# Conditioned transformer block with mLSTM, Fourier and pooling mixers, feed-forward

A Trainium2 kernel in raw Bass, and a series of changes to it. Each change is traced through the code, then its result is given.

The kernel processes 1152 tokens as nine chunks of 128, with most dense work in three groups of 384 columns. The DMA queues stream weight tiles, ScalarE and VectorE split each tile of `w_stream` into a high and a low part, and PE forms each of their products from three matmuls into PSUM banks that ScalarE or VectorE evacuate. The mixer stage projects to scratch in DRAM, and the `ml` functions then run the recurrence over the chunks in both directions `d`, with double-indexed buffers such as `inter[:, d]`. Each engine has its own program, and counted semaphores order every hand-over, for example `s_t`, `s_int`, `s_iev` and `s_num` within one step `x = i * 2 + d`. SBUF is divided among stage stacks, so later stages take over the bytes of earlier ones.

## The inputs

The reference program's inputs, by name, type and shape:

~~~text
x_prompt: float32 [1, 128, 1024]
x_sample: float32 [1, 1024, 1024]
state_C: float32 [1, 1, 2, 4, 128, 128]
state_n: float32 [1, 1, 2, 4, 128]
state_m: float32 [1, 1, 2, 4]
c: float32 [1, 1024]
c_ctx: float32 [1024]
w_ada: float32 [1, 1024, 6144]
b_ada: float32 [1, 6144]
norm_g: float32 [1, 4, 1024]
w_in: float32 [1, 1024, 5648]
b_gate: float32 [1, 2, 2, 4]
w_proj_f: float32 [1, 256, 1024]
w_pool: float32 [1, 4, 64, 64]
pool_scale: float32 [1, 256]
w_proj_p: float32 [1, 256, 1024]
w_proj_m: float32 [1, 512, 1024]
w_out: float32 [1, 1024, 1024]
w_ffn_in: float32 [1, 1024, 5632]
w_ffn_out: float32 [1, 2816, 1024]
~~~

## The kernel

This version passes the check below. Parts that the changes do not touch are left out, as marked.

~~~python
from contextlib import ExitStack
import concourse.bass as bass
import numpy as np
from concourse import mybir
F32 = mybir.dt.float32
F32R = mybir.dt.float32r
ACT = mybir.ActivationFunctionType
ALU = mybir.AluOpType
AX = mybir.AxisListType
P = 128
D = 1024
KT = D // P
LAT, CTX = 1024, 128
T = LAT + CTX
NT = T // P
GW = 384
NG = T // GW
GRID_W = 64
FW = 256
GD = 64
MW = 512
H, DH = 4, 128
NGC = 16
DFF = 2816
FT = DFF // P
WINDOWS = (2, 4, 8, 16)
EPS = 1e-6
RAW, SPL = 4, 4
NEG = -1e30
NJ = NT * H
C1 = DH + 1
Z1_UNITS = (2 * FW + 3 * MW) // P
O_COL = 2 * FW + 3 * MW
GATE_COL = O_COL + MW
MERGE_COL = GATE_COL + NGC
Z2_UNITS = (MW + 3 * D) // P
U_Z1, U_ZG, U_Z2 = 0, Z1_UNITS, Z1_UNITS + 1
U_F = U_Z2 + Z2_UNITS
F_UNITS = 2 * (LAT // P) + 1
U_E = U_F + F_UNITS
E_UNITS = 2 * KT
U_FF = U_E + NG * E_UNITS
FO_K = (8, 7, 7)
FF_UNITS = 2 * FT + len(FO_K) * KT
U_END = U_FF + NG * FF_UNITS
V_C, V_CTX, V_BADA, V_NORM, V_PSC, V_ROWS = 0, 8, 16, 64, 96, 98
CB = {}
# ... lines 48 to 52 left out
CB_W = _at
# ... lines 54 to 95 left out
GD_ABS, GD_LF, GD_AL, GD_SCAN, GD_MCOPY, GD_MTOK = 3, 5, 9, 13, 15, 16
GD_G = GD_MTOK + 1 + 3 + 4 * (NT - 1) + 2 + 2 + 2
GD_LOGS = GD_G + 6
GD_END = GD_LOGS + 1
def build(nc, x_prompt, x_sample, state_C, state_n, state_m, vectors, w_ada, w_stream, b_gate, w_pool,
          k_base, k_cst, k_dft, y_prompt, y_sample, new_C, new_n, new_m):
    z_dram = nc.dram_tensor("z_scratch", (Z1_UNITS + Z2_UNITS, P, T), F32).ap()
    mix_dram = nc.dram_tensor("mix_scratch", (KT, P, T), F32).ap()
    kv_dram = nc.dram_tensor("kv_scratch", (NT, P, 2 * MW), F32).ap()
    g_dram = nc.dram_tensor("g_scratch", (2 * NT, H * P), F32).ap()
    h_dram = nc.dram_tensor("h_scratch", (2 * NT, P, MW), F32).ap()
    with ExitStack() as top:
        def sb(stack, name, shape, dt=F32):
            return stack.enter_context(nc.sbuf_tensor(name, shape, dt))
        def sem(name):
            return top.enter_context(nc.semaphore(name))
        bank = [top.enter_context(nc.psum_tensor(f"bank{i}", [P, 512], F32)) for i in range(8)]
# ... lines 113 to 117 left out
        ident, ones = base[:, 0:P], base[:, P:2 * P]
        vec = sb(top, "vec", [P, V_ROWS])
        silu_c = sb(top, "silu_c", [P, KT, 2])
        mod = sb(top, "mod", [P, 48, 2])
        A1 = sb(top, "A1", [P, KT, 2])
        A2 = sb(top, "A2", [P, KT, 2])
        G1 = sb(top, "G1", [P, KT, 2])
        G2 = sb(top, "G2", [P, KT, 2])
        eps = sb(top, "eps", [P, 1])
        acc = sb(top, "acc", [P, GW])
        rstd = sb(top, "rstd", [P, GW])
        s1 = ExitStack()
        cst = sb(s1, "cst", [P, CB_W])
        K = {n: cst[:, s] for n, s in CB.items()}
        gz = sb(s1, "gz", [P, T])
        s1h = ExitStack()
        h_hi = sb(s1h, "h_hi", [P, KT, T], F32R)
        h_lo = sb(s1h, "h_lo", [P, KT, T], F32R)
        s1a = ExitStack()
# ... lines 137 to 162 left out
        kt_sb = sb(s2, "kt_sb", [P, 2, MW])
        v_sb = sb(s2, "v_sb", [P, 2, H, C1])
        g_sb = sb(s2, "g_sb", [P, 2, H, P])
        lw = sb(s2, "lw", [P, 2, H, P])
        ew = sb(s2, "ew", [P, 2, H, P])
        inter = sb(s2, "inter", [P, 2, H, C1])
        wv = sb(s2, "wv", [P, 2, H, C1])
        num = sb(s2, "num", [P, 2, H, C1])
        den = sb(s2, "den", [P, 2, H])
        sdec_now = sb(s2, "sdec_now", [P, 2, H])
        h_out = sb(s2, "h_out", [P, 2, H, DH])
        st_lat = sb(s2, "st_lat", [P, 2, H, C1])
        st_ctx = sb(s2, "st_ctx", [P, 2, H, C1])
        bg = sb(s2, "bg", [P, NGC])
        sm = sb(s2, "sm", [P, 2, H])
        gts = sb(s2, "gts", [P, NT, NGC])
        def gate(name):
            return sb(s2, name, [P, 2, NT, H])
        lf, absf, lse, cum, al, mtok, mprev, mnew, gneg, em, sdec, wst, carry, blast, mlast = (
# ... lines 182 to 236 left out
        s_wp0 = sem("w_pool_zeroed")
        s_gl, s_gp, s_gd, s_ga, s_gst = (sem(n) for n in ("gate_inputs_landed", "gate_pe", "gate_dve", "gate_act",
                                                          "g_rows_stored"))
        s_ld = [sem(f"chunk_landed{i}") for i in range(2)]
        s_st0 = sem("state_landed")
        s_qk, s_int, s_iev, s_t, s_e, s_p, s_wv, s_intra, s_kvm, s_num, s_den, s_hd, s_cup = (
            sem(n) for n in ("scores_ready", "inter_ready", "inter_evacuated", "logw_ready", "expw_ready",
                             "probs_ready", "wv_ready", "intra_ready", "kv_ready", "num_ready", "den_chain",
                             "h_ready", "state_updated"))
        s_sn = sem("decays_ready")
        s_hst = [sem(f"h_stored{i}") for i in range(2)]
        s_hl = [sem(f"h_landed{i}") for i in range(2)]
        s_hs, s_ht, s_ho = sem("h_summed"), sem("h_transposed"), sem("h_gated")
        s_host = [sem(f"hm_stored{i}") for i in range(2)]
        s_new = sem("new_state_stored")
        s_mx = [sem(f"mx_landed{i}") for i in range(2)]
        s_mxh, s_mxl = sem("mx_high"), sem("mx_low")
        s_mg = [sem(f"merge_landed{i}") for i in range(2)]
        s_ym, s_ya, s_yh, s_yl = (sem(n) for n in ("branches_gated", "y_summed", "y_high", "y_low"))
# ... lines 256 to 260 left out
        ORDER = [("SQ", "h0"), ("ST", "h0"), ("HN", "h0"), ("SQ", "h1"), ("ST", "h1"), ("HN", "h1"), ("SQ", "h2"),
# ... lines 262 to 278 left out
        def wait_applied(eng, n):
            s, w = apply_order[n - 1]
            if s == "HN":
                eng.wait_ge(s_nl, KT * (number[s, w] + 1))
            else:
                eng.wait_ge(s_app, number[s, w] + 1)
        def wait_x(eng, which):
            eng.wait_ge(s_app, number["X", which] + 1)
        def wait_tmp(eng, m):
            for (stage, w), at in tmp_at.items():
                if at <= m - 4 < at + KT:
                    n = KT * number[stage, w] + m - 4 - at + 1
                    eng.wait_ge(s_accs if stage == "SQ" else s_nl, n)
        def halves(g):
            return [(0, GW, 0)] if g < NG - 1 else [(0, LAT - g * GW, 0), (LAT - g * GW, GW, 1)]
        def source(which):
            g = int(which[1])
            return y2[:, :, :] if which[0] in "yo" else xT[:, :, g * GW:(g + 1) * GW]
        def tmp_of(which):
            return tmp1 if which[0] == "h" else tmp3
        def wait_source(eng, which):
# ... lines 300 to 302 left out
            elif kind == "y":
                eng.wait_ge(s_e2e, KT * (g + 1))
            elif kind == "o":
                eng.wait_ge(s_foe, KT * (g + 1))
            else:
                wait_x(eng, f"y{g}")
        def mm3(pe, out, a_hi, a_lo, b_hi, b_lo, start, stop):
            pe.matmul(out, a_hi, b_hi, start=start, stop=False)
            pe.matmul(out, a_hi, b_lo, start=False, stop=False)
            return pe.matmul(out, a_lo, b_hi, start=False, stop=stop)
        def b3(ap, n):
            return ap.unsqueeze(1).broadcast_to((ap.shape[0], n, ap.shape[1]))
        def last(ap, n):
            return ap.unsqueeze(len(ap.shape)).broadcast_to(tuple(ap.shape) + (n,))
        def ktile(k):
            return slice(k * P, (k + 1) * P)
        def e_unit(g, c):
            return U_E + E_UNITS * g + c
        def f_unit(g, c):
            return U_FF + FF_UNITS * g + c
        def slot_count(n, n0):
            if isinstance(n, int):
                return 16 * (n // RAW + 1)
            return (n - n0) * (16 // RAW) + 16 * (n0 // RAW + 1)
        def chunk(i, d):
            if isinstance(i, int) and i == NT - 1:
                return i
            return i if d == 0 else i * -1 + (NT - 2)
        def gcol(a, d, c, h):
            return a[:, d, :, h][:, c:c + 1] if isinstance(c, int) else a[:, d, :, h][:, bass.ds(c, 1)]
        def grow(a, d, c):
            return a[:, d, c] if isinstance(c, int) else a[:, d, bass.ds(c, 1), :].rearrange("p a h -> p (a h)")
        def dft_place(ab, e):
            if e < 8:
                cs, j, lh = e // 4, e // 2 % 2, e % 2
                return ab[:, cs, j, 512 * lh:512 * lh + 512], bank[2 * j + lh][:, :]
            cs, j = e // 2 % 2, e % 2
# ... lines 340 to 342 left out
        def _(sp):
# ... lines 344 to 346 left out
            def load_ada(j, slot, first):
                if not first:
                    sp.wait_ge(s_adam, j - 1)
                sp.dma_start(ada[:, slot], w_ada[bass.ds(j, 1)].rearrange("a p n -> (a p) n")).then_inc(s_ada[slot], 16)
            load_ada(0, 0, True)
            load_ada(1, 1, True)
# ... lines 353 to 381 left out
        def _(pe):
            def unit_ready(n):
                pe.wait_ge(s_wlo, n + 1)
            def W(slot, k):
                return w_hi[:, slot, ktile(k)], w_lo[:, slot, ktile(k)]
# ... lines 387 to 410 left out
            def stat(which):
                q = number["ST", which]
                pe.wait_ge(s_accs, KT * (q + 1))
                if which == "h0":
                    pe.wait_ge(s_const, 32)
                if q:
                    pe.wait_ge(s_sd, q)
                pe.matmul(bank[7][:, 0:GW], ones, acc[:, :], start=True, stop=True).then_inc(s_st, 1)
# ... lines 419 to 429 left out
            def z_units(n0, count, first):
# ... lines 431 to 433 left out
                with pe.Fori(1 if first else 0, count // 4) as i:
                    for u in range(4):
                        z_unit(i * 4 + n0 + u, n0 + u, (n0 + u) % SPL, False)
            def t_pair(i, us, first):
                for u in us:
                    pe.wait_ge(s_zt[u], i * 32 + 32)
# ... lines 440 to 446 left out
            def mixers():
# ... lines 448 to 451 left out
                for i in range(2 * (LAT // P)):
# ... lines 453 to 455 left out
                    if i == 0:
                        pe.wait_ge(s_tdve, 3 * NT)
                        pe.wait_ge(s_zev, 3 * (Z1_UNITS + 1 + Z2_UNITS))
                    if i == LAT // P:
                        pe.wait_ge(s_flo, 4)
# ... lines 461 to 543 left out
            def ml(i, d, st, first):
                x = i * 2 + d
                pe.wait_ge(s_ld[d], i * 80 + 80)
                if not (first and d == 0):
                    pe.wait_ge(s_num, x)
                    pe.wait_ge(s_cup, x)
                for h in range(H):
                    m = pe.matmul(bank[4][:, ktile(h)], k_sb[:, d, h, :], q_sb[:, d, h, :], start=True, stop=True)
                m.then_inc(s_qk, 1)
                for h in range(H):
                    m = pe.matmul(bank[5 + h // 2][:, C1 * (h % 2):C1 * (h % 2 + 1)], q_sb[:, d, h, :],
                                  st[:, d, h, :], start=True, stop=True)
                m.then_inc(s_int, 1)
                pe.wait_ge(s_p, x + 1)
                for h in range(H):
                    m = pe.matmul(bank[7 if h < 2 else 4][:, C1 * (h % 2):C1 * (h % 2 + 1)], ew[:, d, h, :],
                                  v_sb[:, d, h, :], start=True, stop=True)
                m.then_inc(s_intra, 1)
                pe.wait_ge(s_wv, x + 1)
                pe.wait_ge(s_iev, x + 1)
                for h in range(H):
                    m = pe.matmul(bank[5 + h // 2][:, C1 * (h % 2):C1 * (h % 2 + 1)], kt_sb[:, d, ktile(h)],
                                  wv[:, d, h, :], start=True, stop=True)
                m.then_inc(s_kvm, 1)
            def mlstm():
                pe.wait_ge(s_gd, GD_END)
                pe.wait_ge(s_st0, 64)
                pe.wait_ge(s_set, 3)
                for d in range(2):
                    ml(0, d, st_lat, True)
                with pe.Fori(1, NT - 1) as i:
                    for d in range(2):
                        ml(i, d, st_lat, False)
                for d in range(2):
                    ml(NT - 1, d, st_ctx, False)
                pe.wait_ge(s_num, 2 * NT)
                pe.wait_ge(s_cup, 2 * NT)
                def hm(i, us, first):
                    for u in us:
                        pe.wait_ge(s_hs, i * 2 + u + 1)
                        if not first:
                            pe.wait_ge(s_ho, i * 2 + u - 1)
                        for h in range(H):
                            m = pe.transpose(bank[4 + u][:, ktile(h)], hs[:, u, ktile(h)], ident)
                        m.then_inc(s_ht, 1)
                hm(0, (0, 1), True)
                with pe.Fori(1, 4) as i:
                    hm(i, (0, 1), False)
                hm(4, (0,), False)
# ... lines 593 to 613 left out
            def e2(g):
# ... lines 615 to 617 left out
                for c in range(KT):
                    n = U_E + g * E_UNITS + KT + c
                    unit_ready(n)
                    if g or c >= 2:
                        pe.wait_ge(s_e2e, KT * g + c - 1)
                    for k in range(KT):
                        wh, wl = W(n % SPL, k)
# ... lines 625 to 627 left out
            def fi(g):
# ... lines 629 to 632 left out
                def turn(i, first):
                    for u in range(4):
                        unit_ready(i * 4 + (n0 + u))
                        if not (first and g == 0):
                            if u % 2 == 0:
                                pe.wait_ge(s_sa, i * 2 + (FT * g + u // 2 - 1))
                            else:
                                pe.wait_ge(s_ff, i * 2 + (FT * g + u // 2 - 1))
                        for k in range(KT):
                            wh, wl = W((n0 + u) % SPL, k)
# ... lines 643 to 648 left out
            def fo(g):
                pe.wait_ge(s_fl, FT * (g + 1))
                n0 = U_FF + g * FF_UNITS + 2 * FT
                def turn(i, first):
# ... lines 653 to 671 left out
                    if g or x >= 2:
                        pe.wait_ge(s_oe, 6 * g + x - 1)
                    for k in range(4):
                        m = pe.transpose(bank[6 + half][:, ktile(k)], y2[:, 4 * half + k, ktile(t)], ident)
                    m.then_inc(s_ot, 1)
            pe.wait_ge(s_vecc, 1)
            for stage, w in ORDER:
                if stage == "ST":
                    turned = sum(s == "OT" for s, _ in ORDER[:ORDER.index((stage, w))])
                    projected = sum(s == "E2" for s, _ in ORDER[:ORDER.index((stage, w))])
                    if projected:
                        pe.wait_ge(s_e2e, KT * projected)
                    if turned:
                        pe.wait_ge(s_oe, 6 * turned)
                    stat(w)
                elif stage == "MIX":
                    pe.wait_ge(s_nl, KT * NG)
                    z_units(0, Z1_UNITS, True)
                    z_unit(U_ZG, U_ZG, U_ZG % SPL, False)
                    z_units(U_Z2, Z2_UNITS, False)
                    mixers()
# ... lines 693 to 705 left out
        def _(act):
            def split(n, n0):
                slot = n0 % RAW
                act.wait_ge(s_raw[slot], slot_count(n, n0))
                if not (isinstance(n, int) and n < SPL):
                    act.wait_ge(s_unit, n - SPL + 1)
                act.copy(w_hi[:, slot], raw[:, slot]).then_inc(s_whi, 1)
            def silu_vectors():
                act.wait_ge(s_vecc, 1)
# ... lines 715 to 722 left out
                    if m >= 4:
                        wait_tmp(act, m)
                    act.activation(tmp[:, m % 4], src[:, j], ACT.Square).then_inc(s_sq, 1)
            def stat(which):
                q = number["ST", which]
                act.wait_ge(s_st, q + 1)
                if q:
                    wait_applied(act, q)
                else:
                    act.wait_ge(s_set, 1)
                act.activation(rstd[:, :], bank[7][:, 0:GW], ACT.Sqrt, bias=eps[:, 0:1], scale=1.0 / D).then_inc(s_sd, 1)
            def hn(which):
                q, m0, tmp, g = number["HN", which], tmp_at["HN", which], tmp_of(which), int(which[1])
                first = which[0] == "h"
                scale, shift = (A1, mod[:, 0:8]) if first else (A2, mod[:, 24:32])
                if which == "h0":
                    act.wait_ge(s_mod, 1)
                if not first and g:
                    act.wait_ge(s_unit, f_unit(g - 1, 2 * FT))
                if which == "x0":
                    act.wait_ge(s_host[0], 80)
                    act.wait_ge(s_host[1], 64)
                nf = KT * q + sum(len(halves(int(w[1]))) * KT - KT for w in [w for s, w in ORDER if s == "HN"][:q])
                for j in range(KT):
                    t = tmp[:, (m0 + j) % 4]
                    act.wait_ge(s_nx, KT * q + j + 1)
                    for a, b, col in halves(g):
                        act.activation(t[:, a:b], t[:, a:b], ACT.Identity, bias=shift[:, j, col:col + 1],
                                       scale=scale[:, j, col:col + 1]).then_inc(s_nf, 1)
                        nf += 1
                    act.wait_ge(s_nf, nf)
                    out = h_hi[:, j, g * GW:(g + 1) * GW] if first else h2_hi[:, j]
                    act.copy(out, t).then_inc(s_nh, 1)
            def z_turn(i, n0, z0, us, func, first, scale=1.0):
                for u in us:
                    n = i * 4 + (n0 + u)
                    split(n + 2, n0 + u + 2)
                    for b in range(NG):
                        if b == NG - 1:
                            act.wait_ge(s_unit, n + 1)
                        else:
                            act.wait_ge(s_zmm, i * 8 + (2 * (n0 + u) + b + 1))
                        if b == 0 and not (first and z0 + u < 2):
                            act.wait_ge(s_zst[u % 2], i * 32 + 16 * ((z0 + u) // 2))
                        act.activation(z_st[:, u % 2, b * GW:(b + 1) * GW], bank[(3 * (n0 + u) + b) % 4][:, 0:GW],
                                       func, scale=scale).then_inc(s_zev, 1)
            def project():
                z_turn(0, 0, 0, range(4), ACT.Copy, True)
                z_turn(1, 0, 0, range(4), ACT.Copy, False)
                z_turn(2, 0, 0, range(4), ACT.Copy, False, scale=DH ** -0.5)
                z_turn(3, 0, 0, range(4), ACT.Copy, False)
                split(U_ZG + 2, U_ZG + 2)
                for b in range(NG):
                    if b == NG - 1:
                        act.wait_ge(s_unit, U_ZG + 1)
                    else:
                        act.wait_ge(s_zmm, 2 * U_ZG + b + 1)
                    act.copy(gz[:, b * GW:(b + 1) * GW], bank[(3 * U_ZG + b) % 4][:, 0:GW]).then_inc(s_zev, 1)
                with act.Fori(0, Z2_UNITS // 4) as i:
                    z_turn(i, U_Z2, Z1_UNITS, range(4), ACT.Sigmoid, False)
            def t_tile(i, u, first):
# ... lines 784 to 787 left out
                if not first:
                    act.wait_ge(s_kvst[u], i * 16)
                act.copy(kv_st[:, u, 0:MW], bank[5][:, :]).then_inc(s_tact, 1)
            def mixers():
                t_tile(0, 0, True)
# ... lines 793 to 796 left out
                t_tile(4, 0, False)
                act.copy(cb_hi[:].rearrange("p a c -> p (a c)"), K["cb"]).then_inc(s_cbh, 1)
                for i in range(F_UNITS):
                    n = U_F + i
# ... lines 801 to 804 left out
                    if i in (7, 15, 16):
                        for e in range({7: 0, 15: 4, 16: 8}[i], {7: 4, 15: 8, 16: 12}[i]):
# ... lines 807 to 810 left out
                            out, ps = dft_place(ab_hi, e)
                            act.copy(out, ps).then_inc(s_fhi, 1)
                for x in range(6):
                    act.wait_ge(s_cmm, x + 1)
                    if x >= 2:
                        act.wait_ge(s_mst[x % 2], 16 * (x // 2))
                    act.copy(m_st[:, x % 2], bank[4 + x % 2][:, 0:GW]).then_inc(s_mev, 1)
                for g in range(NG):
                    act.wait_ge(s_pmm, g + 1)
                    if g:
                        act.wait_ge(s_cmm, 6 + 2 * g)
                    act.copy(pT[:, 0], bank[4][:, 0:GW]).then_inc(s_pa, 1)
                    for j in range(2):
                        x = 6 + 2 * g + j
                        act.wait_ge(s_cmm, x + 1)
                        act.wait_ge(s_mst[x % 2], 16 * (x // 2))
                        act.activation(m_st[:, x % 2], bank[6 + j][:, 0:GW], ACT.Copy,
                                       scale=vec[:, V_PSC + j:V_PSC + j + 1]).then_inc(s_mev, 1)
                act.wait_ge(s_gd, GD_ABS)
                flat = "p d c h -> p (d c h)"
                act.activation(lse[:].rearrange(flat), absf[:].rearrange(flat), ACT.Exp, scale=-1.0).then_inc(s_ga, 1)
                act.wait_ge(s_ga, 1)
                act.activation(lse[:].rearrange(flat), lse[:].rearrange(flat), ACT.Ln, bias=1.0).then_inc(s_ga, 1)
# ... lines 834 to 843 left out
                    ml(NT - 1, d, False)
            def ml(i, d, first):
                x = i * 2 + d
                c = chunk(i, d)
                act.wait_ge(s_t, x + 1)
                if not first:
                    act.wait_ge(s_intra, x - 1)
                act.activation(ew[:, d].rearrange("p h t -> p (h t)"), lw[:, d].rearrange("p h t -> p (h t)"),
                               ACT.Exp).then_inc(s_e, 1)
                act.copy(sdec_now[:, d], grow(sdec, d, c)).then_inc(s_sn, 1)
                act.wait_ge(s_sn, x + 1)
                act.wait_ge(s_int, x + 1)
                if not first:
                    act.wait_ge(s_num, x - 1)
                for h in range(H):
                    m = act.activation(inter[:, d, h, :], bank[5 + h // 2][:, C1 * (h % 2):C1 * (h % 2 + 1)],
                                       ACT.Copy, scale=sdec_now[:, d, h:h + 1])
                m.then_inc(s_iev, 1)
            def mx(g):
                for k in range(KT):
                    x = KT * g + k
                    act.wait_ge(s_mx[k % 2], 16 * (x // 2 + 1))
                    if g:
                        act.wait_ge(s_unit, e_unit(g - 1, KT))
                    act.copy(mx_hi[:, k], mx_in[:, k % 2]).then_inc(s_mxh, 1)
            def e1(g):
                if g:
# ... lines 871 to 877 left out
            def yhigh(g, c):
                act.wait_ge(s_ya, 2 * (KT * g + c + 1))
                act.copy(yy_hi[:, c], ya[:, c % 2, 0]).then_inc(s_yh, 1)
            def e2(g):
                if g:
                    wait_x(act, f"y{g - 1}")
                for c in range(KT):
                    n = U_E + g * E_UNITS + KT + c
                    split(n + 2, n + 2)
                    act.wait_ge(s_unit, n + 1)
                    act.copy(y2[:, c], bank[6 + c % 2][:, 0:GW]).then_inc(s_e2e, 1)
            def fi(g):
                n0 = U_FF + g * FF_UNITS
                if g:
                    act.wait_ge(s_unit, f_unit(g, 0))
                def high(j, slot):
                    act.wait_ge(s_ff, j + FT * g + 1)
                    act.copy(f_hi[:, bass.ds(j, 1), :].rearrange("p a n -> p (a n)"), ff[:, slot]).then_inc(s_fh, 1)
                def turn(i, first):
                    for u in range(4):
# ... lines 898 to 902 left out
                        if not (first and g == 0):
                            act.wait_ge(s_ff, i * 2 + (FT * g + p - 1))
                        act.activation(sa[:, p], bank[2 * p][:, 0:GW], ACT.Silu).then_inc(s_sa, 1)
                        if not (first and p == 0):
# ... lines 907 to 911 left out
            def fo(g):
# ... lines 913 to 917 left out
                def turn(i):
                    for c in range(4):
# ... lines 920 to 923 left out
                        act.wait_ge(s_unit, n0 + 12 * i + 3 * (c + 1))
                        act.copy(y2[:, i * 4 + c], bank[4 + c % 2][:, 0:GW]).then_inc(s_foe, 1)
                turn(0)
                turn(1)
            def ot(g):
                for x in range(6):
# ... lines 930 to 932 left out
                    if xx >= 2:
                        act.wait_ge(s_ost[half], 16 * (xx // 2))
                    act.copy(o_st[:, half], bank[6 + half][:, :]).then_inc(s_oe, 1)
            silu_vectors()
            split(0, 0)
# ... lines 938 to 946 left out
        def _(dve):
            def split(n, n0):
                slot = n0 % RAW
                dve.wait_ge(s_whi, n + 1)
                dve.tensor_tensor(w_lo[:, slot], raw[:, slot], w_hi[:, slot].bitcast(F32),
                                  ALU.subtract).then_inc(s_wlo, 1)
            def x_evac(i, us, first):
                for u in us:
                    for half in range(2):
# ... lines 956 to 969 left out
                def link(m):
                    n[0] += 1
                    m.then_inc(s_modc, 1)
# ... lines 973 to 975 left out
                def gain(i):
                    return last(vec[:, V_NORM + 8 * i:V_NORM + 8 * (i + 1)], 2)
# ... lines 978 to 996 left out
            def stat(which):
                q = number["ST", which]
                dve.wait_ge(s_sd, q + 1)
                dve.reciprocal(rstd[:, :], rstd[:, :]).then_inc(s_rs, 1)
                dve.wait_ge(s_rs, q + 1)
            def hn(which):
                q, m0, tmp, g = number["HN", which], tmp_at["HN", which], tmp_of(which), int(which[1])
                src = source(which)
                first = which[0] == "h"
                for j in range(KT + 2):
                    if j < KT:
                        if m0 + j >= 4:
                            wait_tmp(dve, m0 + j)
                        dve.tensor_tensor(tmp[:, (m0 + j) % 4], src[:, j], rstd[:, :], ALU.mult).then_inc(s_nx, 1)
                    if j >= 2:
                        jj = j - 2
                        dve.wait_ge(s_nh, KT * q + jj + 1)
                        hi, lo = (h_hi, h_lo) if first else (h2_hi, h2_lo)
                        r = slice(g * GW, (g + 1) * GW) if first else slice(0, GW)
                        m = dve.tensor_tensor(lo[:, jj, r], tmp[:, (m0 + jj) % 4], hi[:, jj, r].bitcast(F32),
                                              ALU.subtract)
                        m.then_inc(s_nl, 1)
            xs = [0]
            def xstage(which):
# ... lines 1021 to 1024 left out
                G = G1 if which[0] == "y" else G2
# ... lines 1026 to 1031 left out
            def project():
                with dve.Fori(0, Z1_UNITS // 4) as i:
                    for u in range(4):
                        split(i * 4 + (u + 2), u + 2)
                split(U_ZG + 2, U_ZG + 2)
                with dve.Fori(0, Z2_UNITS // 4) as i:
                    for u in range(4):
                        split(i * 4 + (U_Z2 + u + 2), U_Z2 + u + 2)
# ... lines 1040 to 1078 left out
            def gates():
# ... lines 1080 to 1090 left out
                def col(d, kind):
                    return gts[:, :, 8 * d + 4 * kind:8 * d + 4 * kind + 4]
# ... lines 1093 to 1120 left out
                NL = NT - 1
# ... lines 1122 to 1148 left out
            def ml(i, d, st, first, base_den):
                x = i * 2 + d
                c = chunk(i, d)
                mask = K["mask_b"] if d else K["mask_f"]
                dve.wait_ge(s_ld[d], i * 80 + 80)
                for h in range(H):
                    m = dve.scalar_tensor_tensor(lw[:, d, h], g_sb[:, d, h], gcol(al, d, c, h), mask, ALU.add,
                                                 ALU.min)
                m.then_inc(s_t, 1)
                if not first:
                    dve.wait_ge(s_kvm, x - 1)
                dve.tensor_tensor(wv[:, d], v_sb[:, d], last(grow(wst, d, c), C1), ALU.mult).then_inc(s_wv, 1)
                dve.wait_ge(s_e, x + 1)
                dve.wait_ge(s_qk, x + 1)
                dve.tensor_tensor(ew[:, d].rearrange("p h t -> p (h t)"), ew[:, d].rearrange("p h t -> p (h t)"),
                                  bank[4][:, :], ALU.mult).then_inc(s_p, 1)
                dve.wait_ge(s_iev, x + 1)
                dve.wait_ge(s_intra, x + 1)
                for hh in range(2):
                    r = slice(2 * hh, 2 * hh + 2)
                    m = dve.tensor_tensor(num[:, d, r].rearrange("p h e -> p (h e)"),
                                          inter[:, d, r].rearrange("p h e -> p (h e)"),
                                          bank[7 if hh == 0 else 4][:, 0:2 * C1], ALU.add)
                m.then_inc(s_num, 1)
                dve.wait_ge(s_num, x + 1)
                dd = num[:, d, :, DH]
                dve.scalar_tensor_tensor(den[:, d], dd, -1.0, dd, ALU.mult, ALU.max).then_inc(s_den, 1)
                dve.wait_ge(s_den, x * 3 + 1)
                dve.tensor_tensor(den[:, d], den[:, d], grow(em, d, c), ALU.max).then_inc(s_den, 1)
                dve.wait_ge(s_den, x * 3 + 2)
                dve.reciprocal(den[:, d], den[:, d]).then_inc(s_den, 1)
                dve.wait_ge(s_den, x * 3 + 3)
                if not first:
                    dve.wait_ge(s_hst[d], i * 16)
                dve.tensor_tensor(h_out[:, d], num[:, d, :, 0:DH], last(den[:, d], DH), ALU.mult).then_inc(s_hd, 1)
                dve.wait_ge(s_kvm, x + 1)
                for h in range(H):
                    m = dve.scalar_tensor_tensor(st[:, d, h], st[:, d, h], gcol(carry, d, c, h),
                                                 bank[5 + h // 2][:, C1 * (h % 2):C1 * (h % 2 + 1)], ALU.mult,
                                                 ALU.add)
                m.then_inc(s_cup, 1)
            def mlstm():
                dve.memset(v_sb[:], 1.0).then_inc(s_set, 1)
                dve.memset(st_ctx[:], 0.0).then_inc(s_set, 1)
                dve.wait_ge(s_ga, 6)
                dve.wait_ge(s_st0, 64)
                for d in range(2):
                    ml(0, d, st_lat, True, 0)
                with dve.Fori(1, NT - 1) as i:
                    for d in range(2):
                        ml(i, d, st_lat, False, 0)
                for d in range(2):
                    ml(NT - 1, d, st_ctx, False, 0)
                def hm_sum(i, u, first):
                    dve.wait_ge(s_hl[u], i * 48 + 48)
                    if not first:
                        dve.wait_ge(s_ht, i * 2 + u - 1)
                    dve.tensor_tensor(hs[:, u], hf_sb[:, u, 0], hf_sb[:, u, 1], ALU.add).then_inc(s_hs, 1)
                def hm_gate(i, u, first):
                    dve.wait_ge(s_ht, i * 2 + u + 1)
                    if not first:
                        dve.wait_ge(s_host[u], i * 16)
                    dve.tensor_tensor(ho[:, u].rearrange("p h t -> p (h t)"),
                                      o_sb[:, u].rearrange("p h t -> p (h t)"), bank[4 + u][:, :],
                                      ALU.mult).then_inc(s_ho, 1)
                def hm(i, us, first):
                    for u in us:
                        hm_sum(i, u, first)
                    for u in us:
                        hm_gate(i, u, first)
                hm(0, (0, 1), True)
                with dve.Fori(1, 4) as i:
                    hm(i, (0, 1), False)
                hm(4, (0,), False)
            def mx(g):
                for k in range(KT):
                    dve.wait_ge(s_mxh, KT * g + k + 1)
                    dve.tensor_tensor(mx_lo[:, k], mx_in[:, k % 2], mx_hi[:, k].bitcast(F32),
                                      ALU.subtract).then_inc(s_mxl, 1)
# ... lines 1228 to 1246 left out
            def e2(g):
                for c in range(KT):
                    n = U_E + g * E_UNITS + KT + c
                    split(n + 2, n + 2)
            def fi(g):
                n0 = U_FF + g * FF_UNITS
                def low(j, slot):
                    dve.wait_ge(s_fh, j + FT * g + 1)
                    sl = bass.ds(j, 1)
                    dve.tensor_tensor(f_lo[:, sl, :].rearrange("p a n -> p (a n)"), ff[:, slot],
                                      f_hi[:, sl, :].rearrange("p a n -> p (a n)").bitcast(F32),
                                      ALU.subtract).then_inc(s_fl, 1)
                def turn(i, first):
                    for u in range(4):
                        split(i * 4 + (n0 + u + 2), n0 + u + 2)
                        if u % 2 == 0:
                            continue
                        p = u // 2
                        dve.wait_ge(s_unit, i * 4 + (n0 + 2 * p + 2))
                        dve.wait_ge(s_sa, i * 2 + (FT * g + p + 1))
                        if not (first and g == 0):
                            dve.wait_ge(s_fl, i * 2 + (FT * g + p - 1))
                        dve.tensor_tensor(ff[:, p], sa[:, p], bank[2 * p + 1][:, 0:GW], ALU.mult).then_inc(s_ff, 1)
                        if not (first and p == 0):
                            low(i * 2 + (p - 1), (p - 1) % 2)
                turn(0, True)
                with dve.Fori(1, FT // 2) as i:
                    turn(i, False)
                low(FT - 1, 1)
            def fo(g):
                n0 = U_FF + g * FF_UNITS + 2 * FT
                for u in range(3 * KT):
                    if n0 + u + 2 < U_END:
                        split(n0 + u + 2, n0 + u + 2)
            dve.memset(eps[:], EPS).then_inc(s_set, 1)
            dve.wait_ge(s_vec, 1)
            dve.tensor_copy(vec[:], bank[4][:, 0:V_ROWS]).then_inc(s_vecc, 1)
            dve.wait_ge(s_vecc, 1)
            dve.wait_ge(s_const, 32)
            with dve.Fori(0, 4) as i:
                x_evac(i, (0, 1), False)
            for half in range(2):
                dve.wait_ge(s_xt, 16 + half + 1)
                dve.tensor_copy(xT[:, 4 * half:4 * half + 4, LAT:T],
                                bank[half][:, :].rearrange("p (k t) -> p k t", k=4)).then_inc(s_xev, 1)
# ... lines 1292 to 1302 left out
        def _(pool):
            def one(ap):
                return ap.rearrange("a p n -> (a p) n")
            def x_load(i, us, first):
                for u in us:
                    if not first:
                        pool.wait_ge(s_xt, i * 4 + 2 * u - 2)
                    pool.dma_start(x_in[:, u], x_sample[0, bass.ds(i * 2 * P + u * P, P), :]).then_inc(s_xin[u], 16)
            x_load(0, (0, 1), True)
            with pool.Fori(1, 4) as i:
                x_load(i, (0, 1), False)
            pool.wait_ge(s_xt, 14)
            pool.dma_start(x_in[:, 0], x_prompt[0]).then_inc(s_xin[0], 16)
            def z_store(i, u, z0, shift):
                z = i * 4 + (z0 + u)
                pool.wait_ge(s_zev, i * 12 + 3 * (z0 + u + shift + 1))
                pool.dma_start(one(z_dram[bass.ds(z, 1)]), z_st[:, u % 2]).then_inc(s_zst[u % 2], 16)
            with pool.Fori(0, Z1_UNITS // 4) as i:
                for u in range(4):
# ... lines 1322 to 1334 left out
            def kv_store(i, u):
                pool.wait_ge(s_tact, i * 4 + 2 * u + 2)
                pool.wait_ge(s_tdve, i * 6 + 3 * u + 3)
                pool.dma_start(one(kv_dram[bass.ds(i * 2 + u, 1)]), kv_st[:, u]).then_inc(s_kvst[u], 16)
            pool.wait_ge(s_unit, U_F)
            t_load(0, 0, True)
# ... lines 1341 to 1366 left out
            pool.dma_start(bg[:], b_gate.rearrange("a d i h -> a (d i h)").broadcast_to((P, NGC))).then_inc(s_gl, 16)
            pool.dma_start(sm[:].rearrange("p d h -> p (d h)"),
                           state_m.rearrange("a e d h -> (a e) (d h)").broadcast_to((P, 2 * H))).then_inc(s_gl, 16)
            for d in range(2):
                pool.dma_start(st_lat[:, d, :, 0:DH], state_C[0, 0, d].rearrange("h k v -> k h v")).then_inc(s_st0, 16)
                pool.dma_start(st_lat[:, d, :, DH], state_n[0, 0, d].rearrange("h k -> k h"), allow_slow_non_contiguous=True).then_inc(s_st0, 16)
            pool.wait_ge(s_gd, GD_END)
            pool.dma_start(g_dram.rearrange("a (h t) -> (a h) t", h=H), g_rows[:, :]).then_inc(s_gst, 16)
            pool.wait_ge(s_gst, 16)
            pool.wait_ge(s_set, 2)
            def ml_load(i, d, first):
                c = chunk(i, d)
                if not first:
                    pool.wait_ge(s_kvm, i * 2 + d - 1)
                t = bass.ds(c * P, P)
                pool.dma_start(q_sb[:, d], z_dram[4:8, :, t].rearrange("a p t -> p a t")).then_inc(s_ld[d], 16)
                pool.dma_start(k_sb[:, d], z_dram[8:12, :, t].rearrange("a p t -> p a t")).then_inc(s_ld[d], 16)
                kv = one(kv_dram[bass.ds(c, 1)])
                pool.dma_start(kt_sb[:, d], kv[:, 0:MW]).then_inc(s_ld[d], 16)
                pool.dma_start(v_sb[:, d, :, 0:DH], kv[:, MW:2 * MW].rearrange("p (h e) -> p h e", h=H)).then_inc(s_ld[d], 16)
                pool.dma_start(g_sb[:, d].rearrange("p h t -> p (h t)"),
                               g_dram[bass.ds(c + NT * d, 1), :].broadcast_to((P, H * P))).then_inc(s_ld[d], 16)
            def ml_store(i, d):
                pool.wait_ge(s_hd, i * 2 + d + 1)
# ... lines 1391 to 1401 left out
            for d in range(2):
                ml_store(NT - 1, d)
                pool.wait_ge(s_cup, 2 * NT - 1 + d)
                pool.dma_start(new_C[0, 0, d].rearrange("h k v -> k h v"), st_ctx[:, d, :, 0:DH]).then_inc(s_new, 16)
                pool.dma_start(new_n[0, 0, d].rearrange("h k -> k h"), st_ctx[:, d, :, DH], allow_slow_non_contiguous=True).then_inc(s_new, 16)
            pool.dma_start(new_m[0], mnew[0:1, :, NT - 1]).then_inc(s_new, 16)
            pool.wait_ge(s_hst[0], 16 * NT)
            pool.wait_ge(s_hst[1], 16 * NT)
            def hm_load(i, u, first):
                if not first:
                    pool.wait_ge(s_ho, i * 2 + u - 1)
                c = i * 2 + u
                pool.dma_start(hf_sb[:, u, 0], one(h_dram[bass.ds(c, 1)])).then_inc(s_hl[u], 16)
                pool.dma_start(hf_sb[:, u, 1], one(h_dram[bass.ds(c + NT, 1)])).then_inc(s_hl[u], 16)
                pool.dma_start(o_sb[:, u], z_dram[16:20, :, bass.ds(c * P, P)].rearrange("a p t -> p a t")).then_inc(s_hl[u], 16)
            def hm_store(i, u):
                pool.wait_ge(s_ho, i * 2 + u + 1)
                c = i * 2 + u
                pool.dma_start(mix_dram[4:8, :, bass.ds(c * P, P)].rearrange("a p t -> p a t"), ho[:, u]).then_inc(s_host[u], 16)
            for u in range(2):
                hm_load(0, u, True)
# ... lines 1423 to 1433 left out
            def mx(g):
                for k in range(KT):
                    x = KT * g + k
                    if x >= 2:
                        pool.wait_ge(s_mxl, x - 1)
                    pool.dma_start(mx_in[:, k % 2], mix_dram[k, :, g * GW:(g + 1) * GW]).then_inc(s_mx[k % 2], 16)
# ... lines 1440 to 1474 left out
def _tiles(w, cols=P):
    k, n = w.shape
    u = np.ascontiguousarray(w.reshape(k // P, P, n // cols, cols).transpose(2, 1, 0, 3)).reshape(n // cols, P, k // P * cols)
    return u
def kernel(**inputs):
# ... lines 1480 to 1505 left out
    for name, v in ins.items():
        arrays[f"in_{name}"] = np.ascontiguousarray(v)
        args[name] = nc.dram_tensor(f"in_{name}", v.shape, F32, kind="ExternalInput").ap()
    for name, shape in outs:
        args[name] = nc.dram_tensor(f"out_{name}", shape, F32, kind="ExternalOutput").ap()
# ... lines 1511 to 1514 left out
~~~

## The check

Each version is built for the chip and then run in the instruction-level simulator with its race detector on. The run must end, and the outputs must be finite and agree with the reference within bounds. A version can fail by a data race (a PSUM bank conflict among them), a semaphore race, a deadlock, NaN or inf, wrong values, a read of memory that it has not written, or a refusal by the build. The simulator fills memory that was never written with NaN and refuses most reads of bytes that still belong to an earlier tile.

## Change 1, to the kernel above

~~~diff
--- before.py
+++ after.py
@@ -850,14 +850,12 @@
                     act.wait_ge(s_intra, x - 1)
                 act.activation(ew[:, d].rearrange("p h t -> p (h t)"), lw[:, d].rearrange("p h t -> p (h t)"),
                                ACT.Exp).then_inc(s_e, 1)
-                act.copy(sdec_now[:, d], grow(sdec, d, c)).then_inc(s_sn, 1)
-                act.wait_ge(s_sn, x + 1)
                 act.wait_ge(s_int, x + 1)
                 if not first:
                     act.wait_ge(s_num, x - 1)
                 for h in range(H):
                     m = act.activation(inter[:, d, h, :], bank[5 + h // 2][:, C1 * (h % 2):C1 * (h % 2 + 1)],
-                                       ACT.Copy, scale=sdec_now[:, d, h:h + 1])
+                                       ACT.Copy, scale=gcol(sdec, d, c, h))
                 m.then_inc(s_iev, 1)
             def mx(g):
                 for k in range(KT):
~~~

The change drops the per-chunk copy of `sdec` into `sdec_now` with its `s_sn` wait, and passes `gcol(sdec, d, c, h)` directly as the scale of the `inter` activations. Two things are to be checked: whether `gcol(sdec, d, c, h)` gives a valid scale operand at the right column for an integer and a loop-variable `c`, and whether `sdec` is complete before these activations read it.

`sdec` comes from `gate`, so its shape is `[P, 2, NT, H]`, and `a[:, d, :, h]` leaves `[P, NT]`. `gcol` takes one column of that, `c:c + 1` for an integer and `bass.ds(c, 1)` for a loop variable, which is the `[P, 1]` operand `sdec[:, d, c, h]`. The dropped copy put `grow(sdec, d, c)` into `sdec_now[:, d]`, whose column `h` is the same element. `chunk` yields `i`, `7 - i` or 8, all inside `NT = 9`. The Trainium skill's page "ScalarE: Activation LUTs" allows a per-partition pointer operand as scale.

The activations stand behind `act.wait_ge(s_t, x + 1)` and `act.wait_ge(s_int, x + 1)`. VectorE raises `s_t` only after `dve.wait_ge(s_ga, 6)`, and PE raises `s_int` only after `pe.wait_ge(s_gd, GD_END)`, so both gate chains have reached those counts.

The dropped copy already read these cells of `sdec` on the same queue behind `s_t`. The read has only moved behind further waits, and the transfer between two ScalarE instructions that `s_sn` guarded is gone.

Verdict: it passes the check.

Result: the version passed the check.

## Change 2, on top of change 1

~~~diff
--- before.py
+++ after.py
@@ -124,6 +124,7 @@
         G1 = sb(top, "G1", [P, KT, 2])
         G2 = sb(top, "G2", [P, KT, 2])
         eps = sb(top, "eps", [P, 1])
+        z_scale = sb(top, "z_scale", [P, Z1_UNITS])
         acc = sb(top, "acc", [P, GW])
         rstd = sb(top, "rstd", [P, GW])
         s1 = ExitStack()
@@ -169,7 +170,6 @@
         wv = sb(s2, "wv", [P, 2, H, C1])
         num = sb(s2, "num", [P, 2, H, C1])
         den = sb(s2, "den", [P, 2, H])
-        sdec_now = sb(s2, "sdec_now", [P, 2, H])
         h_out = sb(s2, "h_out", [P, 2, H, DH])
         st_lat = sb(s2, "st_lat", [P, 2, H, C1])
         st_ctx = sb(s2, "st_ctx", [P, 2, H, C1])
@@ -243,7 +243,6 @@
             sem(n) for n in ("scores_ready", "inter_ready", "inter_evacuated", "logw_ready", "expw_ready",
                              "probs_ready", "wv_ready", "intra_ready", "kv_ready", "num_ready", "den_chain",
                              "h_ready", "state_updated"))
-        s_sn = sem("decays_ready")
         s_hst = [sem(f"h_stored{i}") for i in range(2)]
         s_hl = [sem(f"h_landed{i}") for i in range(2)]
         s_hs, s_ht, s_ho = sem("h_summed"), sem("h_transposed"), sem("h_gated")
@@ -327,7 +326,7 @@
         def chunk(i, d):
             if isinstance(i, int) and i == NT - 1:
                 return i
-            return i if d == 0 else i * -1 + (NT - 2)
+            return i if d == 0 else (NT - 2) - i
         def gcol(a, d, c, h):
             return a[:, d, :, h][:, c:c + 1] if isinstance(c, int) else a[:, d, :, h][:, bass.ds(c, 1)]
         def grow(a, d, c):
@@ -568,7 +567,7 @@
             def mlstm():
                 pe.wait_ge(s_gd, GD_END)
                 pe.wait_ge(s_st0, 64)
-                pe.wait_ge(s_set, 3)
+                pe.wait_ge(s_set, 5)
                 for d in range(2):
                     ml(0, d, st_lat, True)
                 with pe.Fori(1, NT - 1) as i:
@@ -729,7 +728,7 @@
                 if q:
                     wait_applied(act, q)
                 else:
-                    act.wait_ge(s_set, 1)
+                    act.wait_ge(s_set, 3)
                 act.activation(rstd[:, :], bank[7][:, 0:GW], ACT.Sqrt, bias=eps[:, 0:1], scale=1.0 / D).then_inc(s_sd, 1)
             def hn(which):
                 q, m0, tmp, g = number["HN", which], tmp_at["HN", which], tmp_of(which), int(which[1])
@@ -753,7 +752,7 @@
                     act.wait_ge(s_nf, nf)
                     out = h_hi[:, j, g * GW:(g + 1) * GW] if first else h2_hi[:, j]
                     act.copy(out, t).then_inc(s_nh, 1)
-            def z_turn(i, n0, z0, us, func, first, scale=1.0):
+            def z_turn(i, n0, z0, us, func, first):
                 for u in us:
                     n = i * 4 + (n0 + u)
                     split(n + 2, n0 + u + 2)
@@ -764,13 +763,13 @@
                             act.wait_ge(s_zmm, i * 8 + (2 * (n0 + u) + b + 1))
                         if b == 0 and not (first and z0 + u < 2):
                             act.wait_ge(s_zst[u % 2], i * 32 + 16 * ((z0 + u) // 2))
+                        scale = z_scale[:, bass.ds(i * 4 + (z0 + u), 1)] if func is ACT.Copy else 1.0
                         act.activation(z_st[:, u % 2, b * GW:(b + 1) * GW], bank[(3 * (n0 + u) + b) % 4][:, 0:GW],
                                        func, scale=scale).then_inc(s_zev, 1)
             def project():
                 z_turn(0, 0, 0, range(4), ACT.Copy, True)
-                z_turn(1, 0, 0, range(4), ACT.Copy, False)
-                z_turn(2, 0, 0, range(4), ACT.Copy, False, scale=DH ** -0.5)
-                z_turn(3, 0, 0, range(4), ACT.Copy, False)
+                with act.Fori(1, Z1_UNITS // 4) as i:
+                    z_turn(i, 0, 0, range(4), ACT.Copy, False)
                 split(U_ZG + 2, U_ZG + 2)
                 for b in range(NG):
                     if b == NG - 1:
@@ -1277,6 +1276,9 @@
                     if n0 + u + 2 < U_END:
                         split(n0 + u + 2, n0 + u + 2)
             dve.memset(eps[:], EPS).then_inc(s_set, 1)
+            dve.memset(z_scale[:], 1.0).then_inc(s_set, 1)
+            dve.wait_ge(s_set, 2)
+            dve.memset(z_scale[:, 8:12], DH ** -0.5).then_inc(s_set, 1)
             dve.wait_ge(s_vec, 1)
             dve.tensor_copy(vec[:], bank[4][:, 0:V_ROWS]).then_inc(s_vecc, 1)
             dve.wait_ge(s_vecc, 1)
@@ -1371,7 +1373,7 @@
             pool.wait_ge(s_gd, GD_END)
             pool.dma_start(g_dram.rearrange("a (h t) -> (a h) t", h=H), g_rows[:, :]).then_inc(s_gst, 16)
             pool.wait_ge(s_gst, 16)
-            pool.wait_ge(s_set, 2)
+            pool.wait_ge(s_set, 4)
             def ml_load(i, d, first):
                 c = chunk(i, d)
                 if not first:
~~~

The change removes `sdec_now` and `s_sn`, adds a `z_scale` table that lets `project` loop over its turns, rewrites `chunk`, and raises the `s_set` thresholds. Two things are to be checked: whether every `s_set` wait names the count at which the memset it needs has finished, and whether `z_scale` is fully written before `z_turn` reads it and gives each unit its former scale.

Five memsets raise `s_set` in program order: `eps` 1, `z_scale[:]` 2, `z_scale[:, 8:12]` 3, then in `mlstm` `v_sb` 4 and `st_ctx` 5. The Trainium skill's page "PSUM — Partial Sum Buffer" calls the VectorE queue strict FIFO, so each count covers its memset and those before it. `stat` needs `eps` and waits for 3. The pool's loads into `v_sb[:, d, :, 0:DH]` must follow the fill, count 4. PE waits for 5, which covers `st_ctx`.

`dve.wait_ge(s_set, 2)` puts the narrow `z_scale` memset after the wide one. PE's `MIX` branch starts past `pe.wait_ge(s_nl, KT * NG)`, and VectorE's `hn` raises `s_nl` only after `s_sd`, which ScalarE's `stat` raises past count 3. `z_turn` evacuates those products, so both memsets are done.

The column is `i * 4 + u`: 0 to 3 in the first call, 4 to 15 in trips 1 to 3. Trip 2 reads 8 to 11, which hold `DH ** -0.5`; the rest hold 1.0. `(NT - 2) - i` is still `7 - i`.

Verdict: it passes the check.

Result: the version passed the check.

## Change 3, on top of change 2

~~~diff
--- before.py
+++ after.py
@@ -170,6 +170,7 @@
         wv = sb(s2, "wv", [P, 2, H, C1])
         num = sb(s2, "num", [P, 2, H, C1])
         den = sb(s2, "den", [P, 2, H])
+        sdec_now = sb(s2, "sdec_now", [P, 2, H])
         h_out = sb(s2, "h_out", [P, 2, H, DH])
         st_lat = sb(s2, "st_lat", [P, 2, H, C1])
         st_ctx = sb(s2, "st_ctx", [P, 2, H, C1])
@@ -243,6 +244,7 @@
             sem(n) for n in ("scores_ready", "inter_ready", "inter_evacuated", "logw_ready", "expw_ready",
                              "probs_ready", "wv_ready", "intra_ready", "kv_ready", "num_ready", "den_chain",
                              "h_ready", "state_updated"))
+        s_sn = sem("decays_ready")
         s_hst = [sem(f"h_stored{i}") for i in range(2)]
         s_hl = [sem(f"h_landed{i}") for i in range(2)]
         s_hs, s_ht, s_ho = sem("h_summed"), sem("h_transposed"), sem("h_gated")
@@ -728,7 +730,7 @@
                 if q:
                     wait_applied(act, q)
                 else:
-                    act.wait_ge(s_set, 3)
+                    act.wait_ge(s_set, 1)
                 act.activation(rstd[:, :], bank[7][:, 0:GW], ACT.Sqrt, bias=eps[:, 0:1], scale=1.0 / D).then_inc(s_sd, 1)
             def hn(which):
                 q, m0, tmp, g = number["HN", which], tmp_at["HN", which], tmp_of(which), int(which[1])
@@ -849,12 +851,14 @@
                     act.wait_ge(s_intra, x - 1)
                 act.activation(ew[:, d].rearrange("p h t -> p (h t)"), lw[:, d].rearrange("p h t -> p (h t)"),
                                ACT.Exp).then_inc(s_e, 1)
+                act.copy(sdec_now[:, d], grow(sdec, d, c)).then_inc(s_sn, 1)
+                act.wait_ge(s_sn, x + 1)
                 act.wait_ge(s_int, x + 1)
                 if not first:
                     act.wait_ge(s_num, x - 1)
                 for h in range(H):
                     m = act.activation(inter[:, d, h, :], bank[5 + h // 2][:, C1 * (h % 2):C1 * (h % 2 + 1)],
-                                       ACT.Copy, scale=gcol(sdec, d, c, h))
+                                       ACT.Copy, scale=sdec_now[:, d, h:h + 1])
                 m.then_inc(s_iev, 1)
             def mx(g):
                 for k in range(KT):
~~~

The change brings back `sdec_now`, `s_sn` and the copy of the decays in `ml`, and lowers the `s_set` threshold in the activation engine's `stat` from 3 to 1. Two things are to be checked: whether both memsets of `z_scale` are ordered before the activations in `z_turn` read it, and whether `s_sn` reaching `x + 1` means that `sdec_now[:, d]` holds the current chunk's decays.

ScalarE's program opens with `silu_vectors()`, whose first line is `act.wait_ge(s_vecc, 1)`. `s_vecc` is raised by `dve.tensor_copy(vec[:], bank[4][:, 0:V_ROWS])`, which VectorE issues after both `z_scale` memsets. The VectorE queue is strict FIFO, and `dve.wait_ge(s_set, 2)` separates the two memsets, so all 16 columns are final before any `z_turn`. Of the buffers that `s_set` counts, `stat` reads only `eps`, whose memset makes the first increment of `s_set`, so a threshold of 1 covers it.

Each `ml` call raises `s_sn` once, on the copy, and the calls run in the order of `x = i * 2 + d`. `s_sn` at `x + 1` therefore means that this call's copy of `grow(sdec, d, c)` has completed. Its source is ready, since `s_t` at `x + 1` follows `dve.wait_ge(s_ga, 6)`, as it did for the same copy in the kernel above.

Overwriting `sdec_now[:, d]` must follow the activations of step `x - 2`. VectorE raises `s_t` for step `x` after its `s_iev` wait in step `x - 1`, for count `x`, so those reads are complete.

Verdict: it passes the check.

Result: the version passed the check.

## Change 4, on top of change 2

~~~diff
--- before.py
+++ after.py
@@ -1262,7 +1262,7 @@
                         dve.wait_ge(s_unit, i * 4 + (n0 + 2 * p + 2))
                         dve.wait_ge(s_sa, i * 2 + (FT * g + p + 1))
                         if not (first and g == 0):
-                            dve.wait_ge(s_fl, i * 2 + (FT * g + p - 1))
+                            dve.wait_ge(s_fh, i * 2 + (FT * g + p - 1))
                         dve.tensor_tensor(ff[:, p], sa[:, p], bank[2 * p + 1][:, 0:GW], ALU.mult).then_inc(s_ff, 1)
                         if not (first and p == 0):
                             low(i * 2 + (p - 1), (p - 1) % 2)
~~~

The change makes the vector engine's `turn` in `fi` wait on `s_fh` in place of `s_fl`, at the same count, before it overwrites `ff[:, p]`. Two things are to be checked: whether the read of `ff[:, p]` by the earlier `low` is ordered before the overwrite, and whether the `s_fh` count covers the read of that slot by `high`.

Two engines read `ff[:, slot]`: ScalarE in `high`, which raises `s_fh`, and VectorE in `low`, which raises `s_fl`. With `g = 0`, turn 0 ends with `low(0, 0)`, a read of `ff[:, 0]` released by `s_fh` at 1. Turn 1 then issues two `split` subtractions and overwrites `ff[:, 0]` at `p = 0`. The new wait there asks for `s_fh` at `2 + 0 - 1 = 1`, the same event that releases `low(0, 0)`. Its passing says nothing about that read being finished. The `s_unit` wait reaches back, through PE's wait on `s_wlo`, only to turn 0's last `split`, which VectorE issues before `low(0, 0)`.

For `high`, the previous user of slot `p` is `j = i * 2 + p - 2`, whose increment brings `s_fh` to `i * 2 + FT * g + p - 1`. ScalarE's read is covered.

VectorE's own read of `ff` has no semaphore before the overwrite, which is a race under the check. On a chip the strict FIFO queue, with two subtractions in between, would likely keep the read ahead; it is the check's rule that is broken.

Verdict: it fails with a data race.

Result: the version failed with a data race.

~~~text
RaceCondition: Single-core race (core 0)
WRITE(ff) without proper synchronization with prior op READ(ff) which is DVE instruction #828, but this WRITE is only synchronized with DVE instructions through #826.
Prior Instruction I-9277 : DVE TensorTensor wait:S[f_high]>=1 out=[dt.float32r@f_lo_set:[[8448, 128], [1, 384]]] in=[dt.float32@ff_set:[[768, 128], [1, 384]], dt.float32@f_hi_set:[[8448, 128], [1, 384]]] op=AluOpType.subtract  update:S[f_low]++1
Current Instruction I-9304 : DVE TensorTensor wait:S[f_high]>=R[DVE_tmp_9301] out=[dt.float32@ff_set:[[768, 128], [1, 384]]] in=[dt.float32@sa_set:[[768, 128], [1, 384]], dt.float32@bank1_set:[[512, 128], [1, 384]]] op=AluOpType.mult  update:S[f_ready]++1
~~~
